# Two-layer modulated transformer trunk with three attention mixers and gated merging

A Trainium2 kernel in Tile, and a series of changes to it. Each change is traced through the code, then its result is given.

The kernel runs two layers over 512 tokens and 1024 features, held as eight [128, 512] tiles. Each layer normalises and modulates its input into the split operands `uh` and `ul`, projects them in PSUM banks, runs the mixers `c`, `b` and `a`, and merges their gated outputs into the residual. Code such as `prep_stream` and `mixer_ab` is written as generators woven together by events (`need`, `put`), and every instruction is recorded rather than issued. `Recorder` derives dependencies from overlapping regions, gives each tile one of the slots that `SLOTS` lists for its tag (one slot for a tag it does not list), simulates the engines, and emits the chosen order inside `manual_schedule`. Projection weights pass through `wstage` and are split into high and low parts before the projection matmuls read them.

## The inputs

The reference program's inputs, by name, type and shape:

~~~text
x: float32 [1, 512, 1024]
c: float32 [1, 1024]
norm_g: float32 [2, 1024]
w_ada: float32 [2, 1024, 3072]
b_ada: float32 [2, 3072]
w_in: float32 [2, 1024, 8772]
sinks: float32 [2, 8]
w_br_a: float32 [2, 512, 1024]
w_br_b: float32 [2, 512, 1024]
w_br_c: float32 [2, 512, 1024]
w_out: float32 [2, 1024, 1024]
final_g: float32 [1024]
~~~

## The kernel

This version passes the check below. Parts that the changes do not touch are left out, as marked.

~~~python
import heapq
from contextlib import ExitStack
import numpy as np
import concourse.bass as bass
import concourse.tile as tile
from concourse import mybir
from concourse._compat import with_exitstack
import concourse._compat as _compat
def _quiet(msg, *args, **kwargs):
    pass
_compat.warn_once_per_call_stack = _quiet
_compat.log.warn_once_per_call_stack = _quiet
try:
    import concourse.bass as _b
    _b.log.warn_once_per_call_stack = _quiet
except Exception:
    pass
F32 = mybir.dt.float32
F32R = mybir.dt.float32r
BF16 = mybir.dt.bfloat16
AF = mybir.ActivationFunctionType
OP = mybir.AluOpType
D = 1024
S = 512
P = 128
KT = D // P
L = 2
EPS = 1e-6
NEG = -1.0e30
LOW = -3.0e38
TOPK = 128
WARM = 8
FILL = (2, 1, 4, 4, 0, 0, 0, 0)
BIG = 2.0 ** 100
SPACE = {"c0": 865, "c1": 7720, "c2": 1802, "a0": 1361, "a1": 13022, "a2": 500, "b0": 2448, "b1": 10119, "b2": 1676, "ag": 12129, "as": 6930, "t": 2422}
QCOST = 2408
LOAD_AHEAD, SPLIT_AHEAD = 4, 3
SIZES = (512, 512, 512, 512, 256, 64, 4, 512, 128, 128, 512, 512, 512, 512, 512, 1024, 1024, 1024)
NAMES = ("aq", "ak", "av", "ag", "iq", "ik", "iw", "bq", "bk", "bv", "bg", "cq", "ck", "cv", "cg", "ma", "mb", "mc")
OFFS = dict(zip(NAMES, np.cumsum((0,) + SIZES)[:-1].tolist()))
def _cols(name, lo, n):
    return list(range(OFFS[name] + lo, OFFS[name] + lo + n))
FIRST = (
    ("cg0", _cols("cg", 0, 128)),
    ("cg1", _cols("cg", 128, 128)),
    ("mc0", _cols("mc", 0, 128)),
    ("mc1", _cols("mc", 128, 128)),
    ("ik", _cols("ik", 0, 64) + _cols("bv", 64, 64)),
    ("iq0", _cols("iq", 0, 128)),
    ("iq1", _cols("iq", 128, 128)),
)
NF = len(FIRST)
TILES = (
    [("cg2", _cols("cg", 256, 128)), ("cg3", _cols("cg", 384, 128)), ("bk", _cols("bk", 0, 128))]
    + [(f"{n}{i}", _cols(n, 128 * i, 128)) for n in ("cq", "ck", "bq", "bg", "aq", "ak", "ag") for i in range(4)]
    + [(f"{n}{i}", _cols(n, 128 * i, 128)) for n in ("mc", "mb", "ma") for i in range(8) if (n, i) not in (("mc", 0), ("mc", 1))]
)
TIDX = {n: i for i, (n, _) in enumerate(TILES)}
NT = len(TILES)
VCOLS = _cols("cv", 0, 512) + _cols("bv", 0, 64) + _cols("av", 0, 512) + _cols("iw", 0, 4)
VGRP = (364, 364, 364)
VOFF = (0, 364, 728)
class Weave:
    def __init__(self):
        self.items = []
        self.now = 0.0
        self.events = set()
    def run(self, streams):
# ... lines 69 to 122 left out
SLOTS = {"t": 14, "e": 2, "zs": 2, "m2": 2, "zc": 2, "G": 2, "sm": 2, "Y": 5, "Q": 2, "KH": 2, "dot": 2, "dotg": 2,
         "m8": 2, "mx": 2, "nm": 2, "den": 2, "wstage": 4, "whi": 4, "wlo": 4, "ps_z": 3, "ps_s": 5}
class View:
    def __init__(self, tile_, ops, at, dtype):
        self.tile, self.ops, self.at, self.dtype = tile_, ops, at, dtype
# ... lines 128 to 131 left out
    def bitcast(self, dtype):
        return self._with(self.at, dtype, "bitcast", dtype)
    def rearrange(self, how, a):
        assert how == "p (a b) -> p a b"
        n, w = self.at.shape
        at = np.lib.stride_tricks.as_strided(self.at, (n, a, w // a), (self.at.strides[0], self.at.strides[1] * (w // a), self.at.strides[1]))
        return View(self.tile, self.ops + (("rearrange", how, a),), at, self.dtype)
    def unsqueeze(self, d):
        return self._with(np.expand_dims(self.at, d), self.dtype, "unsqueeze", d)
    def to_broadcast(self, shape):
        return self._with(np.broadcast_to(self.at, shape), self.dtype, "to_broadcast", shape)
    @property
    def shape(self):
        return self.at.shape
    def real(self):
        ap = self.tile.real()
        for name, arg, *more in self.ops:
            ap = ap.rearrange(arg, a=more[0]) if more else getattr(ap, name)(arg)
        return ap
# ... lines 151 to 157 left out
class Place:
    def __init__(self, pool, shape, dtype, ap=None):
        self.pool, self.shape, self.dtype, self.ap = pool, tuple(shape), dtype, ap
        n = 1
# ... lines 162 to 167 left out
        self.seen = []
    def real(self):
        if self.ap is None:
            self.ap = self.pool.make(self.shape, self.dtype, self.slot)
        return self.ap
    def view(self):
        return View(self, (), self.at.reshape(self.shape), self.dtype)
class Places:
    def __init__(self, name, pool, n):
        self.name, self.pool, self.fixed = name, pool, not n
        self.tiles = []
    def make(self, shape, dtype, slot):
        return self.pool.tile(list(shape), dtype, name=self.name, tag=f"{self.name}_{slot}", bufs=1)
# ... lines 181 to 184 left out
class Recorder:
    PIPE = 0.17
    CROSS = 0.055
    ROUNDS = 5
    def __init__(self, tc, nc, psum, sbuf):
        self.tc, self.nc, self.psum, self.sbuf = tc, nc, psum, sbuf
        self.classes = {}
        self.list = []
        self.real = {"PE": nc.tensor, "ACT": nc.scalar, "DVE": nc.vector, "POOL": nc.gpsimd, "SP": nc.sync}
    def fixed(self, ap):
        return Place(Places("fixed", None, 0), ap.shape, ap.dtype, ap).view()
    def tile(self, tag, shape, dtype=F32):
        if tag not in self.classes:
            self.classes[tag] = Places(tag, self.psum if tag[:3] == "ps_" else self.sbuf, SLOTS.get(tag, 1))
        c = self.classes[tag]
        c.tiles.append(Place(c, shape, dtype))
        return c.tiles[-1].view()
    def engine(self, name):
        rec = self
        class Engine:
            def __getattr__(self, op):
                return lambda *a, **kw: rec.add({name: (op, a, kw)})
        return Engine()
    def add(self, ways):
        x = Instr()
        x.i = len(self.list)
        op, args, kw = next(iter(ways.values()))
        named = [("out" if "out" not in kw and n == 0 else n, v) for n, v in enumerate(args)] + list(kw.items())
        x.writes = [v for n, v in named if isinstance(v, View) and n in ("out", "accum_out")]
        x.reads = [v for n, v in named if isinstance(v, View) and n not in ("out", "accum_out")]
        x.preds, x.succs = {}, []
        for views, w in ((x.reads, False), (x.writes, True)):
            for v in views:
                t, r = v.tile, v.region()
                if op == "matmul" and w and kw["start"]:
                    r = (r[0], r[1], 0, S)
                keep = []
                for (j, r2, w2) in t.seen:
                    over = r[0] < r2[1] and r2[0] < r[1] and r[2] < r2[3] and r2[2] < r[3]
                    if over and j is not x and (w or w2):
                        x.preds[j.i] = j
# ... lines 226 to 236 left out
    def price(self, x, engine, op, args, kw):
# ... lines 238 to 243 left out
        if op == "dma_start":
            n = 1
            for d in (o or x.reads[0]).shape:
                n *= d
            y.cost, y.lag, y.mode = 0.35 if engine == "SP" else 0.1, n * 4 / 365e3, "dma"
            return y
        n = 1
        for d in o.shape[1:]:
            n *= d
        from_psum = any(v.tile.pool.name[:3] == "ps_" for v in x.reads)
        if engine == "PE":
            if op == "transpose":
                c, y.mode = 0.109, "t"
                y.cost, y.lag = c, c + self.PIPE
            elif args[1].shape[-1] == 64:
                c, y.mode = 4 * n / 2.4e3 / 2 + 0.03, "c"
                y.cost, y.lag = c, 2 * c + self.PIPE
            else:
                rhs, y.mode = args[2], "m"
                c = 4 * n / 2.4e3 + 0.01 if rhs.dtype == F32 else 0.06 if rhs.dtype == BF16 else 0.4375e-3 * n + 0.007
                y.cost, y.lag = c, c + self.PIPE
            return y
        accum = "accum_out" in kw
        if engine == "ACT":
            b = 0.1 if isinstance(kw.get("bias"), View) or isinstance(kw.get("scale"), View) else 0.0
# ... lines 269 to 301 left out
    def forward(self):
        E = {e: {"free": 0.0, "mode": None, "ready": {}, "pend": []} for e in self.real}
        port = dma_free = 0.0
        waiting = {}
        for x in self.list:
            x.left, x.est, x.bound, x.taken = len(x.preds), 0.0, len(x.tiles), False
            for t in x.tiles:
                waiting.setdefault(id(t), []).append(x)
        for c in self.classes.values():
            c.given, c.free = 0, [(0.0, i) for i in range(SLOTS.get(c.name, 1))]
# ... lines 312 to 336 left out
        while len(out) < len(self.list):
            best = None
            for name, e in E.items():
# ... lines 340 to 356 left out
                if mine is None or mine[0] > free + 1e-9:
                    while pend and self.list[pend[0][1]].taken:
                        heapq.heappop(pend)
                    if pend:
                        est, i = pend[0]
                        x = self.list[i]
                        at = max(est, port) if x.alts[name].port else est
                        key = (at, x.prio, i)
                        if (mine is None or key < mine) and not (len(x.alts) > 1 and self.elsewhere(x, name, at, E, port)):
                            mine = key
                        elif mine is None:
                            mine = None
                if mine is not None and (best is None or mine < best[0]):
                    best = (mine, name)
            assert best is not None, "no instruction may go"
            (at, _, i), name = best
            e, x = E[name], self.list[i]
            y = x.alts[name]
            x.taken, x.engine = True, name
            e["ready"].pop(i, None)
            hold = y.cost
            if name == "PE":
                if e["mode"] is not None and y.mode != e["mode"]:
                    hold += 0.18 if "c" in (y.mode, e["mode"]) else 0.08
                e["mode"] = y.mode
            x.start, x.hold = at, hold
            e["free"] = at + hold
            if y.port:
                port = at + hold
            if y.mode == "dma":
                x.end = dma_free = max(at + 1.9, dma_free) + y.lag
            else:
                x.end = at + y.lag + (hold - y.cost)
            out.append(x)
            for s in x.succs:
                s.est = max(s.est, x.end + self.between(x, s))
# ... lines 393 to 413 left out
    def latest(self, end, out):
# ... lines 415 to 436 left out
        return late
    def order(self):
        best = None
        for n in range(self.ROUNDS):
# ... lines 441 to 444 left out
            for x in self.list:
                x.prio = late[x.i]
        for t, slot in best[2]:
            t.slot = slot
        return best[1]
    def emit(self, order):
        def real(v):
            return v.real() if isinstance(v, View) else v
        with self.tc.manual_schedule():
            for x, engine in order:
                y = x.alts[engine]
                getattr(self.real[engine], y.op)(*[real(a) for a in y.args], **{k: real(v) for k, v in y.kw.items()})
phase = [0]
def op(cost, fn, *chunks):
    return ("op", cost, fn, [c + (phase[0],) for c in chunks])
def wait(ns):
    return ("wait", ns)
def need(e):
    return ("need", e)
def put(e):
    return ("set", e)
@with_exitstack
def trunk(ctx, tc, xT, vecs, w_ss, w_gt, w_first, w_t, w_v, w_br, w_o, rope, consts, out):
    nc = tc.nc
    const = ctx.enter_context(tc.tile_pool(name="const", bufs=1))
    sb = ctx.enter_context(tc.tile_pool(name="sb", bufs=1))
    ps = ctx.enter_context(tc.tile_pool(name="ps", bufs=1, space=bass.MemoryType.PSUM))
    dram = ctx.enter_context(tc.tile_pool(name="dram", bufs=1, space=bass.MemoryType.DRAM))
    rec = Recorder(tc, nc, ps, sb)
    PE, ACT, DVE, POOL, SP = (rec.engine(e) for e in ("PE", "ACT", "DVE", "POOL", "SP"))
    def fixed(name, shape, dt=F32):
        return rec.fixed(const.tile(shape, dt, name=name))
    def zbank():
        return rec.tile("ps_z", [P, S])
    def sbank():
        return rec.tile("ps_s", [P, S])
    def ybank():
        return rec.tile("ps_s", [P, S])
    def t512(tag, bufs=None, dt=F32):
        return rec.tile(tag, [P, S], dt)
    def mm(o, lhsT, rhs, start, stop=True):
        PE.matmul(o, lhsT, rhs, start=start, stop=stop, skip_group_check=True)
    f = lambda ap: ap.bitcast(F32)
    def in_psum(*views):
        return any(v.tile.pool.name[:3] == "ps_" for v in views)
    def cast(out, x, scale=None):
        if scale is None:
            ways = {"ACT": ("copy", (out, x), {}), "DVE": ("tensor_copy", (), dict(out=out, in_=x))}
            if not in_psum(x):
                ways["POOL"] = ("tensor_copy", (), dict(out=out, in_=x))
        else:
            ways = {"ACT": ("activation", (out, x, AF.Copy), dict(scale=scale)), "DVE": ("tensor_scalar", (out, x, scale, None), dict(op0=OP.mult))}
        rec.add(ways)
    def both(out, a, b, op_):
        how = ("tensor_tensor", (), dict(out=out, in0=a, in1=b, op=op_))
        rec.add({"DVE": how} if in_psum(a, b) else {"POOL": how, "DVE": how})
# ... lines 501 to 521 left out
    class Chunks:
        LD, LS = LOAD_AHEAD, SPLIT_AHEAD
        def __init__(self, seq):
            self.seq = seq
            self.raw, self.split = {}, {}
            self.used = set()
            self.nload = self.nsplit = 0
        def load(self, upto):
            while self.nload < min(upto + 1, len(self.seq)):
                i = self.nload
                if i >= 4 and i - 4 not in self.used:
                    break
                src, is_raw = self.seq[i][:2]
                n = src.shape[1]
                t = rec.tile("wstage", [P, S], F32)
                SP.dma_start(t[:, :n], src)
                self.raw[i] = (t, n)
                self.nload += 1
        def do_split(self, upto):
            while self.nsplit < min(upto + 1, len(self.seq)):
# ... lines 542 to 544 left out
                if not self.seq[i][1]:
                    t, n = self.raw.pop(i)
                    h = rec.tile("whi", [P, S], F32R)
                    lo = rec.tile("wlo", [P, S], F32R)
# ... lines 549 to 552 left out
                self.nsplit += 1
        def ahead(self, i, first):
            self.load(i + self.LD)
            self.do_split(min(i + self.LS, first + 3))
# ... lines 557 to 569 left out
    def ada_step(l, j, q, w):
        if q == 0:
            st["dot"] = rec.tile("dot", [P, 4], F32)
# ... lines 573 to 575 left out
    def ada_ss(l, j, q):
        return op(0, lambda w: ada_step(l, j, q, w), (w_ss[l, j, q], True))
    def ada_load(j):
        st["wada", j] = [rec.tile("Y", [P, 2 * S], F32) for _ in range(2)]
        for i in range(2):
            SP.dma_start(st["wada", j][i].rearrange("p (a b) -> p a b", a=2), w_ss[0, j, 2 * i:2 * i + 2].rearrange("q p s -> p q s"))
    def ada_first(j):
        o = rec.tile("dot", [P, 4], F32)
        for i in range(2):
            w, m = st["wada", j][i], 8 * i + j
            if j < 2:
                for q in range(2):
                    for _ in range(FILL[4 * j + 2 * i + q]):
                        mm(st["nbank" if j else "warm"][:, :P], f(nones), w[:, S * q:S * q + P], not j)
            DVE.scalar_tensor_tensor(w, w, 1.0, csr, op0=OP.mult, op1=OP.mult, accum_out=o[:, i:i + 1])
            DVE.tensor_tensor(out=mods[0][:, m:m + 1], in0=o[:, i:i + 1], in1=b_ada[0][:, m:m + 1], op=OP.add)
        DVE.scalar_tensor_tensor(amul[0][:, j:j + 1], mods[0][:, 8 + j:9 + j], 1.0, g_sb[0][:, j:j + 1], op0=OP.add, op1=OP.mult)
    def ada_g(l, j, q):
        def fn(w):
            if q == 0:
                st["dotg"] = rec.tile("dotg", [P, 2], F32)
            dot(l, 16 + j, q, w, st["dotg"])
        return op(0, fn, (w_gt[l, j, q], True))
    FULL, HALVES = slice(0, S), (slice(0, S // 2), slice(S // 2, S))
    def square(k, xk, cs_):
# ... lines 601 to 617 left out
    def rstd_of(t):
        ACT.activation(t, t, AF.Ln, bias=epst, scale=-1.0 / D)
        ACT.activation(t, t, AF.Exp, scale=-0.5)
    def times_rstd(xk, cs_=FULL):
        DVE.tensor_tensor(out=xk[:, cs_], in0=xk[:, cs_], in1=st["rstd"][:, cs_], op=OP.mult)
    def make_u(l, k, xk, cs_=FULL):
        t = t512("e", 2)[:, cs_]
        sc, sh = amul[l][:, k:k + 1], mods[l][:, k:k + 1]
        if cs_.start == 0:
            st["uh"][k] = t512(f"uh{k}", 1, F32R)
            st["ul"][k] = t512(f"ul{k}", 1, F32R)
        for o in (st["uh"][k][:, cs_], t):
            rec.add({"ACT": ("activation", (o, xk[:, cs_], AF.Identity), dict(scale=sc, bias=sh)),
                     "DVE": ("tensor_scalar", (o, xk[:, cs_], sc, sh), dict(op0=OP.mult, op1=OP.add))})
        both(st["ul"][k][:, cs_], t, f(st["uh"][k][:, cs_]), OP.subtract)
# ... lines 633 to 648 left out
    def rope_evac(z):
        zs, m2, zc = t512("zs"), t512("m2"), t512("zc")
        cast(zs, z)
        for a, b in ((0, 32), (32, 0), (64, 96), (96, 64)):
            SP.dma_start(m2[a:a + 32], zs[b:b + 32])
        DVE.tensor_tensor(out=zc, in0=z, in1=cos_t, op=OP.mult)
        both(m2, m2, sin_t, OP.mult)
        both(zc, zc, m2, OP.add)
        return zc
    H0, H1 = slice(0, 64), slice(64, 128)
    def key_and_value(z):
# ... lines 660 to 671 left out
        v = st["vb"] = rec.tile("vb", [P, 4, P], F32)
        cast(v[:, :, 64:128], tb.rearrange("p (a b) -> p a b", a=4)[:, :, 64:128])
        return zc
    def stack_q(r, scale=None, sbuf=True):
        q = rec.tile("Q", [P, 2, S], F32R)
        for e, (a, b) in enumerate(((H0, H1), (H1, H0))):
            if scale is None:
                cast(q[a, e], r[a])
                both(q[b, e], r[a], f(q[a, e]), OP.subtract)
            else:
                cast(q[a, e], r[a], scale)
                DVE.scalar_tensor_tensor(q[b, e], r[a], scale, f(q[a, e]), op0=OP.mult, op1=OP.subtract)
        return q
    def new_kh():
        return rec.tile("KH", [P, 2, S], F32R)
    klow = [fixed(f"klow{i}", [P, 2, S], F32R) for i in range(2)]
    for kz in klow:
        POOL.memset(f(kz[H1, 0]), 0.0)
        POOL.memset(f(kz[H0, 1]), 0.0)
    st["nk"] = 0
    def stack_k(r, sbuf=True):
        kh, kl = new_kh(), klow[st["nk"] % 2]
        st["nk"] += 1
        for e, (a, b) in enumerate(((H0, H1), (H1, H0))):
            cast(kh[a, e], r[a])
            cast(kh[b, e], f(kh[a, e]))
            both(kl[a, e], r[a], f(kh[a, e]), OP.subtract)
        return kh, kl
    def evac(name, z):
        kind = name[:2] if name[2:] else name
        if kind in ("ag", "bg", "cg"):
            gate_evac(z, name)
        elif kind in ("ma", "mb", "mc"):
            m_evac(z, name)
        elif kind == "cq":
            st[name] = stack_q(z, 0.125, sbuf=False)
        elif kind == "ck":
            st[name] = stack_k(z, sbuf=False)
        elif kind in ("aq", "bq", "iq"):
            st[name] = stack_q(rope_evac(z))
        elif kind == "ak":
            st[name] = stack_k(rope_evac(z))
        elif name == "ik":
            r = key_and_value(z)
            kh, kl = st["ki"] = new_kh(), rec.tile("KI", [P, S], F32R)
            cast(kh[:, 0], r)
            both(kl, r, f(kh[:, 0]), OP.subtract)
        elif name == "bk":
            r = rope_evac(z)
            kb = st["kb"] = rec.tile("vc", [P, 4, S], F32R)
            for kv, (a, b) in enumerate(((H0, H1), (H1, H0))):
                cast(kb[a, kv], r[a])
                cast(kb[b, kv], f(kb[a, kv]))
                both(kb[a, 2 + kv], r[a], f(kb[a, kv]), OP.subtract)
                both(kb[b, 2 + kv], r[a], f(kb[a, kv]), OP.subtract)
    def ttile(l, name):
        def half(h):
            def fn(w):
                if h == 0:
                    st["zt", name] = zbank()
                z = st["zt", name]
                hi, lo = w
                for i in range(4):
                    k = 4 * h + i
                    wh, wl = hi[:, 128 * i:128 * i + 128], lo[:, 128 * i:128 * i + 128]
                    mm(z, wh, st["uh"][k], k == 0, False)
                    mm(z, wh, st["ul"][k], False, False)
                    mm(z, wl, st["uh"][k], False, k == 7)
                if h == 1:
                    evac(name, st.pop(("zt", name)))
            return op(QCOST, fn, (w_t[l, TIDX[name], h], False))
        return [half(0), half(1)]
    def first_phase(l):
# ... lines 745 to 759 left out
        def chunks(k):
            return (w_first[l, k, :, 0:512], False), (w_first[l, k, :, 512:896], False)
# ... lines 762 to 766 left out
            for k in (0, 1):
                for cs_ in HALVES:
                    mms(k, w[2 * k:2 * k + 2], cs_)
        if l == 0:
            yield op(0, lambda: ada_load(3))
            yield op(0, lambda: ada_first(2))
        def next_u(k):
            times_rstd(st["x"][k])
            make_u(l, k, st["x"][k])
        yield op(0, lambda: next_u(2))
        yield op(9000, two if l else two0, *chunks(0), *chunks(1))
        for k in range(2, KT):
            if k + 1 < KT:
                if l == 0:
                    if k + 2 < KT:
                        yield op(0, lambda k=k: ada_load(k + 2))
                    yield op(0, lambda k=k: ada_first(k + 1))
                yield op(0, lambda k=k: next_u(k + 1))
            def fn(*w, k=k):
                if l == 0 and k == 3:
                    load_consts()
                mms(k, w, FULL)
            yield op(4500, fn, *chunks(k))
    def v_phase(l):
        def prep():
            st["vc"] = rec.tile("vc", [P, 4, S], F32)
            st["va"] = rec.tile("va", [P, 4, S], F32)
            st["iw"] = rec.tile("iw", [P, 4, 4], F32)
# ... lines 795 to 799 left out
                def fn(w, g=g, k=k, n=n, o=o):
                    if k == 0:
                        st["vps"] = [sbank(), zbank(), zbank(), zbank()] if g == 1 else [sbank() for _ in range(4)]
                    hi, lo = w
                    for t in range(4):
                        z = st["vps"][t]
                        ts = slice(128 * t, 128 * t + 128)
                        mm(z[:, :n], st["uh"][k][:, ts], hi[:, :n], k == 0, False)
                        mm(z[:, :n], st["uh"][k][:, ts], lo[:, :n], False, False)
                        mm(z[:, :n], st["ul"][k][:, ts], hi[:, :n], False, k == 7)
                        if k == 7:
                            for name, a, b, sc in dests:
                                a0, b0 = max(a, o), min(b, o + n)
                                if a0 < b0:
                                    dst = st[name][:, t, a0 - a:b0 - a]
                                    src = z[:, a0 - o:b0 - o]
                                    if name == "iw":
                                        DVE.tensor_scalar(dst, src, sc, None, op0=OP.mult)
                                    else:
                                        cast(dst, src)
                yield op(1930, fn, (w_v[l, g, k][:, :n], False))
    def indexer():
        def dots(i, h):
            W = 128 * (i + 1)
            def fn():
                p = sbank()
                q = st[f"iq{h // 2}"]
                e = h % 2
                kh, kl = st["ki"]
                ts = slice(128 * i, 128 * i + 128)
                mm(p[:, :W], q[:, e, ts], kh[:, 0, :W], True)
                mm(p[:, :W], q[:, e, ts], kl[:, :W], False)
                r = t512("e", 2)
                rec.add({"ACT": ("activation", (r[:, :W], p[:, :W], AF.Relu), {}), "DVE": ("tensor_scalar", (r[:, :W], p[:, :W], 0.0, None), dict(op0=OP.max))})
                if h == 0:
                    st["score", i] = rec.tile(f"score{i}", [P, W], F32)
                s = st["score", i]
                acc = tri0[:, 384 - 128 * i:512] if h == 0 else s
                DVE.scalar_tensor_tensor(s, r[:, :W], st["iw"][:, i, h:h + 1], acc, op0=OP.mult, op1=OP.add)
# ... lines 839 to 844 left out
    def m8_tile():
        return rec.tile("m8", [P, 8], F32)
# ... lines 847 to 852 left out
                def fn(i=i):
                    s = st["score", i]
                    m8 = m8_tile()
                    DVE.max(m8, s)
                    DVE.match_replace(s, m8, s, LOW)
# ... lines 858 to 864 left out
    def finish_pair(b, p, y):
        t = t512("e", 2)
        DVE.tensor_tensor(out=t, in0=y, in1=st.pop(f"{b}g{p}"), op=OP.mult)
        y2 = rec.tile("Y", [P, 2 * S], F32R)
        yh, yl = y2[:, :S], y2[:, S:]
        cast(yh, t)
        both(yl, t, f(yh), OP.subtract)
        st[f"y{b}", p] = (yh, yl)
    def cpos(e, j):
        return ((3 * e, 0), (1 + 3 * e, 0), (2, 256 * e), (1 + 3 * e, 384))[j]
    def c_qk(p):
        def fn():
            q = st[f"cq{p}"]
            kh, kl = st[f"ck{p}"]
            zb, pt = [None] * 5, [None] * 5
            for i in (3, 2, 0, 1):
                ts, W = slice(128 * i, 128 * i + 128), 128 * i + 128
                o, first = [None] * 2, [False] * 2
                for e in range(2):
                    bk, c0 = apos(e, i)
                    if zb[bk] is None:
                        zb[bk], first[e] = sbank(), True
                    o[e] = zb[bk][:, c0:c0 + W]
                for e in range(2):
                    mm(o[e], q[:, e, ts], kh[:, e, :W], first[e])
                for e in range(2):
                    mm(o[e], q[:, e, ts], kl[:, e, :W], False)
                for e in range(2):
                    mm(o[e][:, W - 128:], ident_b, cmask_b, False)
            for bk in (0, 3, 1, 4, 2):
                z = zb[bk]
                t = pt[bk] = t512("t", 10)
                u32 = mybir.dt.uint32
                rec.add({"ACT": ("activation", (t, z, AF.Abs), {}),
                         "DVE": ("tensor_scalar", (t.bitcast(u32), z.bitcast(u32), 0x7FFFFFFF, None), dict(op0=OP.bitwise_and))})
                ACT.activation(t, t, AF.Exp, scale=-1.0)
                ACT.activation(t, t, AF.Ln, bias=1.0)
                DVE.scalar_tensor_tensor(t, z, 0.0, t, op0=OP.min, op1=OP.subtract)
                fill(t[:, 511:512], BIG)
                back = t[:, 0:511][:, ::-1]
                DVE.tensor_tensor_scan(back, z[:, 1:512][:, ::-1], back, BIG, op0=OP.add, op1=OP.subtract)
                ACT.activation(t, t, AF.Exp, scale=-1.0)
            st["p", p] = pt
        return op(2700, fn)
    def mixer_c():
        for p in range(4):
            yield need(f"ck{p}")
            yield wait(SPACE["c0"])
            yield c_qk(p)
            yield wait(SPACE["c1"])
# ... lines 915 to 921 left out
        phase[0] = 2
    def apos(e, i):
        return ((1 + 3 * e, 384), (2, 256 * e), (1 + 3 * e, 0), (3 * e, 0))[i]
    def bpos(e, i):
        return ((2 + e, 256), (2 + e, 0), (e, 0), (e, 256))[i]
    def btpos(e, j):
        return ((e, 0), (e, 256), (2 + e, 0), (2 + e, 256))[j]
    def keys(b, i):
        return (0, 128 * (i + 1)) if b != "b" else (max(0, 128 * (i - 1)), 256 if i else 128)
    def softmax_qk(b, p):
        def fn():
            q = st[f"{b}q{p}"]
            pos = apos if b == "a" else bpos
            nb = 5 if b == "a" else 4
            banks = [None] * nb
            pt = [None] * nb
            mx = rec.tile("mx", [P, 8], F32)
            nm = rec.tile("nm", [P, 8], F32)
            den = rec.tile("den", [P, 8], F32)
            es = (0, 1)
            for i in (3, 2, 0, 1) if b == "a" else (2, 3, 1, 0):
                ts = slice(128 * i, 128 * i + 128)
                k0, W = keys(b, i)
                o, first = [None] * 2, [False] * 2
                for e in es:
                    bk, c0 = pos(e, i)
                    if banks[bk] is None:
                        banks[bk], pt[bk], first[e] = sbank(), t512("t", 10), True
                    o[e] = banks[bk][:, c0:c0 + W]
                if b == "a":
                    kh, kl = st[f"ak{p}"]
                    mask = st["score", i] if i else tri0[:, 384:512]
                else:
                    kb, kv = st["kb"], p // 2
                    mask = band if i else band[:, 128:256]
                for e in es:
                    mm(o[e], q[:, e, ts], (kh[:, e] if b == "a" else kb[:, kv])[:, k0:k0 + W], first[e])
                for e in es:
                    mm(o[e], q[:, e, ts], (kl[:, e] if b == "a" else kb[:, 2 + kv])[:, k0:k0 + W], False)
                for e in es:
                    bk, c0 = pos(e, i)
                    DVE.tensor_tensor_reduce(out=pt[bk][:, c0:c0 + W], in0=o[e], in1=mask, scale=1.0, scalar=LOW,
                                             op0=OP.add, op1=OP.max, accum_out=mx[:, 4 * e + i:4 * e + i + 1])
            for e in range(2):
                h = 2 * p + e
                es = slice(4 * e, 4 * e + 4)
                if b == "a":
                    DVE.tensor_scalar(nm[:, es], mx[:, es], -0.125, None, op0=OP.mult)
                else:
                    DVE.tensor_scalar(nm[:, es], mx[:, es], sk8[:, 8 * st["l"] + h:8 * st["l"] + h + 1], -0.125, op0=OP.max, op1=OP.mult)
                for i in (3, 2, 1, 0):
                    bk, c0 = pos(e, i)
                    t = pt[bk][:, c0:c0 + keys(b, i)[1]]
                    ACT.activation(t, t, AF.Exp, bias=nm[:, 4 * e + i:4 * e + i + 1], scale=0.125,
                                   accum_out=den[:, 4 * e + i:4 * e + i + 1])
                if b == "b":
                    ACT.activation(mx[:, es], nm[:, es], AF.Exp, bias=sink[:, 8 * st["l"] + h:8 * st["l"] + h + 1])
                    DVE.tensor_tensor(out=den[:, es], in0=den[:, es], in1=mx[:, es], op=OP.add)
                DVE.reciprocal(den[:, es], den[:, es])
                for i in (3, 2, 1, 0):
                    bk, c0 = pos(e, i)
                    t = pt[bk][:, c0:c0 + keys(b, i)[1]]
                    r = den[:, 4 * e + i:4 * e + i + 1]
                    rec.add({"DVE": ("tensor_scalar", (t, t, r, None), dict(op0=OP.mult)), "ACT": ("activation", (t, t, AF.Copy), dict(scale=r))})
            st["p", p] = pt
        return op(1900 if b == "a" else 1400, fn)
    def softmax_tr(b, p):
        def fn():
            pt = st.pop(("p", p))
            pos, tpos = (bpos, btpos) if b == "b" else (apos, cpos)
            nb = 4 if b == "b" else 5
            tb, PT, left = [None] * nb, [None] * nb, [0] * nb
            for e in range(2):
                for j in range(4):
                    left[tpos(e, j)[0]] += 1
            for e in range(2):
                for j in range(4):
                    bk, c0 = tpos(e, j)
                    if tb[bk] is None:
                        tb[bk] = sbank()
                    for i in (range(j, min(4, j + 2)) if b == "b" else range(j, 4)):
                        sbk, s0 = pos(e, i)
                        kc = s0 + 128 * j - keys(b, i)[0]
                        PE.transpose(tb[bk][:, c0 + 128 * (i - j):c0 + 128 * (i - j) + 128], pt[sbk][:, kc:kc + 128], ident)
                    left[bk] -= 1
                    if not left[bk]:
                        W = 384 if b == "b" and bk >= 2 else 512
                        PT[bk] = t512("t", 10)
                        cast(PT[bk][:, :W], tb[bk][:, :W])
            st["pt", p] = PT
        return op(1520 if b == "b" else 2180, fn)
    def softmax_pv(b, p):
        def fn():
            y = ybank()
            PT = st.pop(("pt", p))
            tpos = btpos if b == "b" else cpos
            for j in range(4):
                W = min(256, S - 128 * j) if b == "b" else S - 128 * j
                for e in range(2):
                    bk, c0 = tpos(e, j)
                    h = 2 * p + e
                    c = 64 * (h // 4 if b == "b" else h)
                    mm(y[64 * e:64 * e + 64, 128 * j:128 * j + W], st["v" + b][:, j, c:c + 64], PT[bk][:, c0:c0 + W], j == 0)
            finish_pair(b, p, y)
            if b == "c":
                hold_topk(st["yc", p][0])
        return op(1500 if b == "b" else 2200, fn)
    def mixer_ab(b):
# ... lines 1030 to 1032 left out
        for p in range(4):
# ... lines 1034 to 1041 left out
            if p:
                yield need("brc" if b == "b" else "brb")
            yield softmax_pv(b, p)
            yield put(f"{b}pv{p}")
        yield put("y" + b)
        phase[0] = 4 if b == "a" else 3
    def prep_stream(l):
        for b in "cba":
            for p in range(4):
                if (b, p) == ("b", 0):
                    yield need("yc")
                    yield ttile(l, "bk")
                if b == "c" and p < 2:
                    yield need("idx")
                elif p >= 2:
                    yield need(f"{b}free{p - 2}")
                elif b == "b":
                    yield need(f"cfree{p + 2}")
                elif b == "a":
                    yield need(f"bfree{p + 2}")
                yield ttile(l, f"{b}q{p}")
                if b != "b":
# ... lines 1064 to 1073 left out
    def branch_item(l, b, d):
        def fn(w):
            z = zbank()
            hi, lo = w
            for k in range(4):
                yh, yl = st[f"y{b}", k]
                wh, wl = hi[:, 128 * k:128 * k + 128], lo[:, 128 * k:128 * k + 128]
                mm(z, wh, yh, k == 0, False)
                mm(z, wh, yl, False, False)
                mm(z, wl, yh, False, k == 3)
            s = st.pop(f"m{b}{d}")
            if b == "c":
                st["mg", d] = rec.tile(f"xm{d}", [P, S], F32)
                DVE.tensor_tensor(out=st["mg", d], in0=z, in1=s, op=OP.mult)
                return
            g = st["mg", d]
            DVE.tensor_tensor(out=s, in0=z, in1=s, op=OP.mult)
            both(g, g, s, OP.add)
            if b == "a":
                if d % 4 == 0:
                    st["mh", d // 4] = rec.tile(("vc", "va")[d // 4], [P, 4, S], F32R)
                if d % 2 == 0:
                    st["ml", d // 2] = rec.tile("Q" if d < 4 else "KH", [P, 2, S], F32R)
                mh, ml = st["mh", d // 4][:, d % 4], st["ml", d // 2][:, d % 2]
                cast(mh, g)
                both(ml, g, f(mh), OP.subtract)
# ... lines 1100 to 1120 left out
    def out_phase(l):
        def begin():
            st["xn"] = [None] * KT
            if l + 1 < L:
                st["xsave"] = [rec.fixed(dram.tile([P, S], F32, name=f"xsave{k}")) for k in range(KT)]
# ... lines 1126 to 1135 left out
        def load(d):
            xr = t512("G", 2)
            SP.dma_start(xr, st_src(d))
            st["xn"][d] = rec.tile(f"xm{d}", [P, S], F32)
            return xr
# ... lines 1141 to 1147 left out
        def save(d):
            if l + 1 < L:
                ACT.dma_start(st["xsave"][d], st["xn"][d])
        def after(cs_):
            rstd(cs_)
            if l + 1 < L:
                if cs_.start == 0:
                    st["uh"], st["ul"] = [None] * KT, [None] * KT
                for k in (0, 1):
                    times_rstd(st["xn"][k], cs_)
                    make_u(l + 1, k, st["xn"][k], cs_)
                return
            for g in range(4):
                o = t512("t", 10)
                for i in range(2):
                    d = 2 * g + i
                    both(o[:, 256 * i:256 * i + 256], st["xn"][d][:, cs_], st["rstd"][:, cs_], OP.mult)
                SP.dma_start(out[:, 2 * g:2 * g + 2, cs_], o.rearrange("p (a b) -> p a b", a=2))
        for d in range(KT - 2):
            def fn(*ws, d=d):
                z, xr = zbank(), load(d)
                mms(d, ws, z, FULL)
                update(d, z, xr, FULL)
                save(d)
# ... lines 1172 to 1186 left out
    def start():
        st["uh"], st["ul"] = [None] * KT, [None] * KT
        st["warm"] = ybank()
        for _ in range(WARM):
            mm(st["warm"][:, :P], f(nones), f(nones), True)
        e = fixed("e", [P, 8], F32)
        ACT.activation(e, csb, AF.Exp, scale=-1.0)
        DVE.tensor_scalar(e, e, 1.0e38, 1.0, op0=OP.min, op1=OP.add)
        DVE.reciprocal(e, e)
        DVE.tensor_tensor(out=cs, in0=csb, in1=e, op=OP.mult)
        for h in range(2):
            d, p = t512("t", 10), zbank()
            (DVE, POOL)[h].tensor_tensor(out=d.rearrange("p (a b) -> p a b", a=4), in0=ident.unsqueeze(1).to_broadcast([P, 4, P]),
                                         in1=cs[:, 4 * h:4 * h + 4].unsqueeze(2).to_broadcast([P, 4, P]), op=OP.mult)
            mm(p, f(nones), d, True)
            ACT.activation(csr[:, S * h:S * h + S], p, AF.Copy, scale=-1.0)
        POOL.tensor_scalar(sk8, sink, 8.0, None, op0=OP.mult)
        xx = [rec.tile(t, [P, 4, S], F32) for t in ("vc", "va")]
        x = st["x"] = [xx[k // 4][:, k % 4] for k in range(KT)]
        nb = st["nbank"] = st["rstd"] = sbank()
        def norm(cs_):
            for k in range(0, KT, 2):
                SP.dma_start(xx[k // 4][:, k % 4:k % 4 + 2, cs_], xT[:, k:k + 2, cs_])
            prev = None
            for k in range(0, KT, 2):
                t = t512("t", 10)
                a, b = t[:, :S // 2], t[:, S // 2:]
                ACT.activation(t.rearrange("p (a b) -> p a b", a=2), xx[k // 4][:, k % 4:k % 4 + 2, cs_], AF.Square)
                if cs_.start == 0:
                    if k:
                        DVE.tensor_tensor(out=t, in0=t, in1=prev, op=OP.add)
                    if k == 6:
                        DVE.tensor_tensor(out=a, in0=a, in1=b, op=OP.add)
                        mm(nb[:, cs_], f(nones), a, True)
                else:
                    both(a, a, b, OP.add)
                    mm(nb[:, cs_], f(nones), a, False, k == 6)
                prev = t
            rstd_of(nb[:, cs_])
        norm(HALVES[0])
        for k in (0, 1):
            times_rstd(x[k], HALVES[0])
        ada_load(0)
        ada_first(0)
        ch.load(1)
        make_u(0, 0, x[0], HALVES[0])
        norm(HALVES[1])
        for k in (0, 1):
            times_rstd(x[k], HALVES[1])
        ada_load(1)
        ada_first(1)
        make_u(0, 1, x[1], HALVES[0])
        make_u(0, 0, x[0], HALVES[1])
        make_u(0, 1, x[1], HALVES[1])
        ch.load(3)
        ada_load(2)
    sin_t = cos_t = tri0 = band = ident_b = cmask_b = None
    def load_consts():
# ... lines 1245 to 1287 left out
def _layout(inputs):
# ... lines 1289 to 1293 left out
    A = {}
# ... lines 1295 to 1320 left out
    A["rope"] = np.ascontiguousarray(np.stack([np.tile(cos, (4, 1)), np.concatenate([-sin, sin, -sin, sin], 0)], 1))
# ... lines 1322 to 1329 left out
def kernel(**inputs):
    import concourse.bacc as bacc
    from concourse.bass_utils import run_bass_kernel_spmd
    A = _layout(inputs)
    nc = bacc.Bacc("TRN2", target_bir_lowering=False, num_devices=1)
    t = {n: nc.dram_tensor("in_" + n, v.shape, mybir.dt.from_np(v.dtype), kind="ExternalInput").ap() for n, v in A.items()}
    o = nc.dram_tensor("out_0", (P, KT, S), F32, kind="ExternalOutput").ap()
# ... lines 1337 to 1343 left out
~~~

## The check

Each version is built for the chip and then run in the instruction-level simulator with its race detector on. The run must end, and the outputs must be finite and agree with the reference within bounds. A version can fail by a data race (a PSUM bank conflict among them), a semaphore race, a deadlock, NaN or inf, wrong values, a read of memory that it has not written, or a refusal by the build. The simulator fills memory that was never written with NaN and refuses most reads of bytes that still belong to an earlier tile. Tile gives a tile its slot at its first write; tiles of one tag take their slots in the order in which the code first writes them, while other ready work may be reordered; a deadlock over slots is found when the kernel is built.

## Change 1, to the kernel above

~~~diff
--- before.py
+++ after.py
@@ -30,10 +30,10 @@
 LOW = -3.0e38
 TOPK = 128
 WARM = 8
-FILL = (2, 1, 4, 4, 0, 0, 0, 0)
 BIG = 2.0 ** 100
 SPACE = {"c0": 865, "c1": 7720, "c2": 1802, "a0": 1361, "a1": 13022, "a2": 500, "b0": 2448, "b1": 10119, "b2": 1676, "ag": 12129, "as": 6930, "t": 2422}
 QCOST = 2408
+BKEY = "cfree2"
 LOAD_AHEAD, SPLIT_AHEAD = 4, 3
 SIZES = (512, 512, 512, 512, 256, 64, 4, 512, 128, 128, 512, 512, 512, 512, 512, 1024, 1024, 1024)
 NAMES = ("aq", "ak", "av", "ag", "iq", "ik", "iw", "bq", "bk", "bv", "bg", "cq", "ck", "cv", "cg", "ma", "mb", "mc")
@@ -366,10 +366,12 @@
                             mine = key
                         elif mine is None:
                             mine = None
-                if mine is not None and (best is None or mine < best[0]):
-                    best = (mine, name)
+                if mine is not None:
+                    asked = max(free, self.list[mine[2]].est)
+                    if best is None or (mine[0], asked, mine) < best[:3]:
+                        best = (mine[0], asked, mine, name)
             assert best is not None, "no instruction may go"
-            (at, _, i), name = best
+            (at, _, i), name = best[2:]
             e, x = E[name], self.list[i]
             y = x.alts[name]
             x.taken, x.engine = True, name
@@ -377,7 +379,7 @@
             hold = y.cost
             if name == "PE":
                 if e["mode"] is not None and y.mode != e["mode"]:
-                    hold += 0.18 if "c" in (y.mode, e["mode"]) else 0.08
+                    hold += 0.095 if "c" in (y.mode, e["mode"]) else 0.0
                 e["mode"] = y.mode
             x.start, x.hold = at, hold
             e["free"] = at + hold
@@ -583,10 +585,6 @@
         o = rec.tile("dot", [P, 4], F32)
         for i in range(2):
             w, m = st["wada", j][i], 8 * i + j
-            if j < 2:
-                for q in range(2):
-                    for _ in range(FILL[4 * j + 2 * i + q]):
-                        mm(st["nbank" if j else "warm"][:, :P], f(nones), w[:, S * q:S * q + P], not j)
             DVE.scalar_tensor_tensor(w, w, 1.0, csr, op0=OP.mult, op1=OP.mult, accum_out=o[:, i:i + 1])
             DVE.tensor_tensor(out=mods[0][:, m:m + 1], in0=o[:, i:i + 1], in1=b_ada[0][:, m:m + 1], op=OP.add)
         DVE.scalar_tensor_tensor(amul[0][:, j:j + 1], mods[0][:, 8 + j:9 + j], 1.0, g_sb[0][:, j:j + 1], op0=OP.add, op1=OP.mult)
@@ -718,12 +716,12 @@
             both(kl, r, f(kh[:, 0]), OP.subtract)
         elif name == "bk":
             r = rope_evac(z)
-            kb = st["kb"] = rec.tile("vc", [P, 4, S], F32R)
+            kh, kl = st["kb"] = new_kh(), new_kh()
             for kv, (a, b) in enumerate(((H0, H1), (H1, H0))):
-                cast(kb[a, kv], r[a])
-                cast(kb[b, kv], f(kb[a, kv]))
-                both(kb[a, 2 + kv], r[a], f(kb[a, kv]), OP.subtract)
-                both(kb[b, 2 + kv], r[a], f(kb[a, kv]), OP.subtract)
+                cast(kh[a, kv], r[a])
+                cast(kh[b, kv], f(kh[a, kv]))
+                both(kl[a, kv], r[a], f(kh[a, kv]), OP.subtract)
+                both(kl[b, kv], r[a], f(kh[a, kv]), OP.subtract)
     def ttile(l, name):
         def half(h):
             def fn(w):
@@ -952,12 +950,13 @@
                     kh, kl = st[f"ak{p}"]
                     mask = st["score", i] if i else tri0[:, 384:512]
                 else:
-                    kb, kv = st["kb"], p // 2
+                    kh, kl = st["kb"]
+                    kv = p // 2
                     mask = band if i else band[:, 128:256]
                 for e in es:
-                    mm(o[e], q[:, e, ts], (kh[:, e] if b == "a" else kb[:, kv])[:, k0:k0 + W], first[e])
+                    mm(o[e], q[:, e, ts], kh[:, e if b == "a" else kv][:, k0:k0 + W], first[e])
                 for e in es:
-                    mm(o[e], q[:, e, ts], (kl[:, e] if b == "a" else kb[:, 2 + kv])[:, k0:k0 + W], False)
+                    mm(o[e], q[:, e, ts], kl[:, e if b == "a" else kv][:, k0:k0 + W], False)
                 for e in es:
                     bk, c0 = pos(e, i)
                     DVE.tensor_tensor_reduce(out=pt[bk][:, c0:c0 + W], in0=o[e], in1=mask, scale=1.0, scalar=LOW,
@@ -1049,7 +1048,7 @@
         for b in "cba":
             for p in range(4):
                 if (b, p) == ("b", 0):
-                    yield need("yc")
+                    yield need(BKEY)
                     yield ttile(l, "bk")
                 if b == "c" and p < 2:
                     yield need("idx")
@@ -1196,7 +1195,7 @@
         DVE.tensor_tensor(out=cs, in0=csb, in1=e, op=OP.mult)
         for h in range(2):
             d, p = t512("t", 10), zbank()
-            (DVE, POOL)[h].tensor_tensor(out=d.rearrange("p (a b) -> p a b", a=4), in0=ident.unsqueeze(1).to_broadcast([P, 4, P]),
+            DVE.tensor_tensor(out=d.rearrange("p (a b) -> p a b", a=4), in0=ident.unsqueeze(1).to_broadcast([P, 4, P]),
                                          in1=cs[:, 4 * h:4 * h + 4].unsqueeze(2).to_broadcast([P, 4, P]), op=OP.mult)
             mm(p, f(nones), d, True)
             ACT.activation(csr[:, S * h:S * h + S], p, AF.Copy, scale=-1.0)
@@ -1223,17 +1222,23 @@
                     mm(nb[:, cs_], f(nones), a, False, k == 6)
                 prev = t
             rstd_of(nb[:, cs_])
+        def busy(n, v):
+            for _ in range(n):
+                mm(st["warm"][:, :P], f(nones), v[:, :P], True)
         norm(HALVES[0])
+        ada_load(0)
+        ch.load(1)
+        busy(3, ch.raw[0][0])
+        busy(4, ch.raw[1][0])
+        ada_first(0)
         for k in (0, 1):
             times_rstd(x[k], HALVES[0])
-        ada_load(0)
-        ada_first(0)
-        ch.load(1)
+            busy(2, x[k])
         make_u(0, 0, x[0], HALVES[0])
         norm(HALVES[1])
+        ada_load(1)
         for k in (0, 1):
             times_rstd(x[k], HALVES[1])
-        ada_load(1)
         ada_first(1)
         make_u(0, 1, x[1], HALVES[0])
         make_u(0, 0, x[0], HALVES[1])
~~~

The change replaces the `FILL` matmuls with `busy`, reorders startup, retunes the scheduler's choice and costs, keeps `st["kb"]` in two `KH` tiles, and lets `bk` start after `cfree2`. Two things are to be checked: whether `bk` can take both `KH` slots while `ck3` awaits its readers without a circular wait, and whether each `busy` matmul reads only loaded bytes and writes a `warm` bank still held.

`KH` has two slots, held by `ck2` and `ck3` when `bk` asks for two. `bk`'s high tile follows `ck2`, so it waits for `c_qk(2)`; its low tile waits for `c_qk(3)`. `c_qk(3)` reads `cq3` and `ck3`, which `prep_stream` yields before `bk`, and writes `ps_s` and `t` tiles. Until it writes `KH`, `bk` uses its weight tiles, `ps_z`, `zs`, `m2` and `zc`, so it holds nothing that `c_qk(3)` wants and no circle forms. Later `ak0` and `ak1` wait for the slots until `softmax_qk("b", 3)` has read both tiles; it needs `bq3`, which `prep_stream` yields before any tile of `a`. The keys have left the tag `vc`, so they no longer wait for the readers of `st["vc"]`.

`ch.load(1)` records the DMAs of chunks 0 and 1 before `busy(3, ch.raw[0][0])` and `busy(4, ch.raw[1][0])`, and no split has popped them. `busy` reads `v[:, :P]`, 128 columns, while every printed chunk of `w_first` has 512 or 384. For `x[k]`, columns 0 to 127 lie inside `HALVES[0]`, loaded by `norm(HALVES[0])`.

`Recorder` orders each read after those writes. `warm` is one `ps_s` tile whose accesses, all in `start`, keep its slot until the last `busy`; nothing reads its values.

Verdict: it passes the check.

Result: the version passed the check.

## Change 2, on top of change 1

~~~diff
--- before.py
+++ after.py
@@ -209,7 +209,10 @@
         x = Instr()
         x.i = len(self.list)
         op, args, kw = next(iter(ways.values()))
-        named = [("out" if "out" not in kw and n == 0 else n, v) for n, v in enumerate(args)] + list(kw.items())
+        if op == "pairs":
+            named = [(("out", "in", "in")[n], v) for q in args for n, v in enumerate(q)]
+        else:
+            named = [("out" if "out" not in kw and n == 0 else n, v) for n, v in enumerate(args)] + list(kw.items())
         x.writes = [v for n, v in named if isinstance(v, View) and n in ("out", "accum_out")]
         x.reads = [v for n, v in named if isinstance(v, View) and n not in ("out", "accum_out")]
         x.preds, x.succs = {}, []
@@ -252,7 +255,11 @@
             n *= d
         from_psum = any(v.tile.pool.name[:3] == "ps_" for v in x.reads)
         if engine == "PE":
-            if op == "transpose":
+            if op == "pairs":
+                w = [q[2].shape[-1] for q in args]
+                c, y.mode = 0.095 + sum(max(0.112, 0.4375e-3 * max(v) + 0.007) for v in zip(w[::2], w[1::2])), "r"
+                y.cost, y.lag = c, c + self.PIPE
+            elif op == "transpose":
                 c, y.mode = 0.109, "t"
                 y.cost, y.lag = c, c + self.PIPE
             elif args[1].shape[-1] == 64:
@@ -379,7 +386,7 @@
             hold = y.cost
             if name == "PE":
                 if e["mode"] is not None and y.mode != e["mode"]:
-                    hold += 0.095 if "c" in (y.mode, e["mode"]) else 0.0
+                    hold += 0.095 if {"c", "r"} & {y.mode, e["mode"]} else 0.0
                 e["mode"] = y.mode
             x.start, x.hold = at, hold
             e["free"] = at + hold
@@ -455,6 +462,10 @@
         with self.tc.manual_schedule():
             for x, engine in order:
                 y = x.alts[engine]
+                if y.op == "pairs":
+                    for q in y.args:
+                        self.real[engine].matmul(*[real(a) for a in q], start=False, stop=True, skip_group_check=True)
+                    continue
                 getattr(self.real[engine], y.op)(*[real(a) for a in y.args], **{k: real(v) for k, v in y.kw.items()})
 phase = [0]
 def op(cost, fn, *chunks):
@@ -486,6 +497,8 @@
         return rec.tile(tag, [P, S], dt)
     def mm(o, lhsT, rhs, start, stop=True):
         PE.matmul(o, lhsT, rhs, start=start, stop=stop, skip_group_check=True)
+    def pairs(quads):
+        rec.add({"PE": ("pairs", tuple(quads), {})})
     f = lambda ap: ap.bitcast(F32)
     def in_psum(*views):
         return any(v.tile.pool.name[:3] == "ps_" for v in views)
@@ -682,10 +695,7 @@
         return q
     def new_kh():
         return rec.tile("KH", [P, 2, S], F32R)
-    klow = [fixed(f"klow{i}", [P, 2, S], F32R) for i in range(2)]
-    for kz in klow:
-        POOL.memset(f(kz[H1, 0]), 0.0)
-        POOL.memset(f(kz[H0, 1]), 0.0)
+    klow = [fixed(f"klow{i}", [P, S], F32R) for i in range(2)]
     st["nk"] = 0
     def stack_k(r, sbuf=True):
         kh, kl = new_kh(), klow[st["nk"] % 2]
@@ -693,7 +703,7 @@
         for e, (a, b) in enumerate(((H0, H1), (H1, H0))):
             cast(kh[a, e], r[a])
             cast(kh[b, e], f(kh[a, e]))
-            both(kl[a, e], r[a], f(kh[a, e]), OP.subtract)
+            both(kl[a], r[a], f(kh[a, e]), OP.subtract)
         return kh, kl
     def evac(name, z):
         kind = name[:2] if name[2:] else name
@@ -870,6 +880,15 @@
         st[f"y{b}", p] = (yh, yl)
     def cpos(e, j):
         return ((3 * e, 0), (1 + 3 * e, 0), (2, 256 * e), (1 + 3 * e, 384))[j]
+    def low_parts(q, kl, pos, banks, b):
+        quads = []
+        for ij in ((1, 0), (3, 3), (2, 2), (0, 1)):
+            for e, i in enumerate(ij):
+                k0, W = keys(b, i)
+                bk, c0 = pos(e, i)
+                hp = (H0, H1)[e]
+                quads.append((banks[bk][:, c0:c0 + W], q[hp, e, 128 * i:128 * i + 128], kl(e)[hp, k0:k0 + W]))
+        pairs(quads)
     def c_qk(p):
         def fn():
             q = st[f"cq{p}"]
@@ -886,9 +905,8 @@
                 for e in range(2):
                     mm(o[e], q[:, e, ts], kh[:, e, :W], first[e])
                 for e in range(2):
-                    mm(o[e], q[:, e, ts], kl[:, e, :W], False)
-                for e in range(2):
                     mm(o[e][:, W - 128:], ident_b, cmask_b, False)
+            low_parts(q, lambda e: kl, apos, zb, "c")
             for bk in (0, 3, 1, 4, 2):
                 z = zb[bk]
                 t = pt[bk] = t512("t", 10)
@@ -948,17 +966,21 @@
                     o[e] = banks[bk][:, c0:c0 + W]
                 if b == "a":
                     kh, kl = st[f"ak{p}"]
-                    mask = st["score", i] if i else tri0[:, 384:512]
                 else:
                     kh, kl = st["kb"]
                     kv = p // 2
+                for e in es:
+                    mm(o[e], q[:, e, ts], kh[:, e if b == "a" else kv][:, k0:k0 + W], first[e])
+            low_parts(q, lambda e: kl if b == "a" else kl[:, kv], pos, banks, b)
+            for i in (3, 2, 0, 1) if b == "a" else (2, 3, 1, 0):
+                k0, W = keys(b, i)
+                if b == "a":
+                    mask = st["score", i] if i else tri0[:, 384:512]
+                else:
                     mask = band if i else band[:, 128:256]
                 for e in es:
-                    mm(o[e], q[:, e, ts], kh[:, e if b == "a" else kv][:, k0:k0 + W], first[e])
-                for e in es:
-                    mm(o[e], q[:, e, ts], kl[:, e if b == "a" else kv][:, k0:k0 + W], False)
-                for e in es:
                     bk, c0 = pos(e, i)
+                    o[e] = banks[bk][:, c0:c0 + W]
                     DVE.tensor_tensor_reduce(out=pt[bk][:, c0:c0 + W], in0=o[e], in1=mask, scale=1.0, scalar=LOW,
                                              op0=OP.add, op1=OP.max, accum_out=mx[:, 4 * e + i:4 * e + i + 1])
             for e in range(2):
~~~

The change computes the low-key score terms with 64-row matmuls issued together through `pairs`, alternating row halves, and shrinks `klow` to one [P, S] plane without zeroed halves. Two things are to be checked: whether neighbouring matmuls in `low_parts` on different row halves always write different PSUM banks, and whether each `q[hp, e]` and `kl(e)[hp]` half holds the operands whose product the full-height matmul supplied.

Through `apos`, `low_parts` writes `zb` entries 2, 4, 0, 3, 1, 4, 1, 2, with the row halves alternating `H0`, `H1`. Adjacent entries differ. Yet the first and the eighth share entry 2, because `apos` puts `i = 1` of both heads at `(2, 256 * e)`: columns 0 to 255 from rows 0 to 63, and columns 256 to 511 from rows 64 to 127.

`pairs` records all eight as one instruction and `emit` issues them as plain matmuls, so `Recorder` sets no dependency between them. The Trainium skill's PSUM page says that different row tiles cannot access one bank at the same time and that software must synchronise them. Distance in the list is no wait, and disjoint columns are still the same bank.

`q[hp, e]` is the high part of head `e`, and `kl[a]` holds that head's low key. The old zeroed half made the full-height product the same; for `b` only the low-times-low term goes. This place holds. The race shows first in `c_qk(0)`, the first caller of `low_parts`, between the two writes of entry 2.

Verdict: it fails with a data race.

Result: the version failed with a data race.

~~~text
PsumBankConflict: PSUM bank conflict (core 0): PE WRITE(ps_s_1450) and the earlier PE WRITE(ps_s_1450) both use PSUM bank 7, partitions 0-31, and nothing orders them: the earlier instruction is PE instruction #637 and engine PE is only synchronized with PE instructions through #600. PSUM collision: two Tensor Engine matmuls from different row tiles (stationary operands at SBUF partitions 0 and 64, tiling mode 64x128) write the same PSUM bank quadrant (partitions 0-127 and 0-127) without ordering. The PE array runs different row tiles of one tiling mode concurrently; on trn2 this is NRT error 1004 (PSUM_COLLISION) at 4 or more fp32 columns per matmul and silently wrong sums at 1-2 columns. Order the two with a semaphore wait, or put them on different banks. (neuron-cc's scheduler fences such pairs, in a pass concourse does not run; Tile serializes the accesses to each PSUM bank.)
[cut]
~~~

## Change 3, to the kernel above

~~~diff
--- before.py
+++ after.py
@@ -45,7 +45,7 @@
     ("cg1", _cols("cg", 128, 128)),
     ("mc0", _cols("mc", 0, 128)),
     ("mc1", _cols("mc", 128, 128)),
-    ("ik", _cols("ik", 0, 64) + _cols("bv", 64, 64)),
+    ("ik", _cols("ik", 0, 64) + _cols("ik", 0, 64)),
     ("iq0", _cols("iq", 0, 128)),
     ("iq1", _cols("iq", 128, 128)),
 )
@@ -57,9 +57,9 @@
 )
 TIDX = {n: i for i, (n, _) in enumerate(TILES)}
 NT = len(TILES)
-VCOLS = _cols("cv", 0, 512) + _cols("bv", 0, 64) + _cols("av", 0, 512) + _cols("iw", 0, 4)
-VGRP = (364, 364, 364)
-VOFF = (0, 364, 728)
+VCOLS = _cols("cv", 0, 512) + _cols("bv", 0, 128) + _cols("av", 0, 512) + _cols("iw", 0, 4)
+VGRP = (386, 386, 384)
+VOFF = (0, 386, 772)
 class Weave:
     def __init__(self):
         self.items = []
~~~

The change fills the second half of the `ik` tile with the `ik` columns again, moves all 128 `bv` columns into `VCOLS`, and resizes `VGRP` and `VOFF`. Two things are to be checked: whether the column ranges in `v_phase`'s `dests` match the new `VCOLS` order, and whether rows 64 to 127 of the `z` that `key_and_value` turns into `vb[:, :, 64:128]` hold the `bv` values expected there.

`VCOLS` used to hold 512 `cv`, 64 `bv`, 512 `av` and 4 `iw` columns, 1092 in all; now `bv` has 128 and the total is 1156, which 386 + 386 + 384 covers. The `av` range moves from 576–1088 to 640–1152, and `iw` from 1088 to 1152. The diff edits no line of `v_phase`, so any fixed edges in `dests`, whose lines are left out, still fit 64 `bv` columns.

`key_and_value` is also unedited: it still runs `cast(v[:, :, 64:128], tb.rearrange("p (a b) -> p a b", a=4)[:, :, 64:128])`, taking the second half of `vb` from rows 64 to 127 of the `ik` tile. Those rows were `_cols("bv", 64, 64)`; they are now `_cols("ik", 0, 64)`, so the indexer key lands where values belong.

`softmax_pv` reads `st["vb"]` at `c = 64 * (h // 4)` for mixer `b`. Heads 4 to 7, that is `p` 2 and 3, use columns 64 to 127 and so weigh indexer keys. `branch_item` sums all four pairs into every output tile, so finite but wrong numbers reach the whole output.

Verdict: it gives wrong values.

Result: the version gave wrong values.

~~~text
output 0 (1, 512, 1024): relative error 1.308e+00 (under 2e-2 is asked for); farthest at (0, 70, 866): 30.05618667602539 for -11.027130126953125
~~~
